# A change to a kernel

A Trainium2 kernel in raw Bass. Each change is traced through the code before it is run; then its result is given, and at the end why.

## The inputs

From the reference program:

~~~python
D_MODEL = 2048
BATCH = 1
SEQ = 256
DEPTH = 2
CHUNK = 64
N_MIXERS = 2
Q_BLOCK = 128
MLA_HEADS = 16
QK_NOPE = 128
QK_ROPE = 64
V_HEAD = 128
Q_LORA = 512
KV_LORA = 512
ROPE_THETA = 10000.0
MLA_QK = QK_NOPE + QK_ROPE
MLA_WIDTH = MLA_HEADS * V_HEAD
MLA_IN = Q_LORA + KV_LORA + QK_ROPE + MLA_WIDTH
ML_HEADS = 8
ML_QK = 128
ML_V = 256
ML_QK_WIDTH = ML_HEADS * ML_QK
ML_WIDTH = ML_HEADS * ML_V
CONV_W = 4
ML_IN = 2 * ML_QK_WIDTH + 2 * ML_WIDTH + 2 * ML_HEADS + ML_WIDTH
ALPHA = (2 * DEPTH) ** 0.25
BETA = (8 * DEPTH) ** -0.25
EPS = 1e-6
DEPTH_2 = 1
HEAD_DIM = 128
N_HEADS_A = D_MODEL // 256
N_KV_A = max(1, N_HEADS_A // 4)
N_HEADS_B = D_MODEL // 256
GRID_W = 64
NA_ROWS = 8
NA_COLS = 16
ROPE_AXIS_DIM = HEAD_DIM // 2
D_FF = -(-(8 * D_MODEL) // (3 * 256)) * 256
NORM_EPS = 1e-6
D_IN = sum(IN_SPLITS)
_drawn_inputs = setup_inputs
def setup_inputs(seed=0):
    out = dict(first_inputs(seed))
    for name, value in second_inputs(seed + 1).items():
        if name != "x":
            out[name + "_2"] = value
    return out
def setup_inputs(seed=0):
    import zlib
    import numpy as np
    out = dict(_drawn_inputs(seed))
    spreads = {}
    factors = {'mla_q_norm': 8.0,
     'mla_kv_norm': 8.0,
     'ml_conv_b': 8.0,
     'ml_head_norm': 8.0,
     'b_ada_2': 3.21,
     'norm1_w_2': 8.0,
     'q_norm_w_2': 8.0,
     'k_norm_w_2': 8.0,
     'nat_rpb_2': 8.0,
     'norm2_w_2': 3.644}
    for name, (base, spread) in spreads.items():
        noise = np.random.default_rng([zlib.crc32(name.encode()), seed]).standard_normal(out[name].shape)
        drawn = base * np.exp(spread * noise) if base else spread * noise
        out[name] = __import__('jax').numpy.asarray(drawn.astype(out[name].dtype))
    for name, factor in factors.items():
        out[name] = (out[name] * factor).astype(out[name].dtype)
    return out
~~~

## The kernel

This version passes the check below. Parts that the changes do not touch are left out, as marked.

~~~python
from contextlib import ExitStack
import concourse.bass as bass
from concourse import mybir
import numpy as np
ALU = mybir.AluOpType
ACT = mybir.ActivationFunctionType
AX_X = mybir.AxisListType.X
F32 = mybir.dt.float32
F32R = mybir.dt.float32r
I32 = mybir.dt.int32
P = 128
SEQ = 256
TOK = SEQ // P
D = 2048
KD = D // P
COLS = 1024
HALF = 512
RING = 4
EPS = 1e-6
NEG = -3.0e38
MLA_H, NOPE, ROPE, LORA = 16, 128, 64, 512
MLA_SCALE = float(NOPE + ROPE) ** -0.5
ALPHA = 4.0 ** 0.25
ML_H, ML_QK, ML_V = 8, 128, 256
ML_SCALE = float(ML_QK) ** -0.5
TAPS = 4
N_A, N_KV, HD = 8, 2, 128
GRID_W, NA_COLS, REL_R, REL_C = 64, 16, 6, 31
# ... lines 29 to 33 left out
for _name, _n in (("q_norm", 4), ("kv_norm", 4), ("ln_w0", 16), ("ln_b0", 16), ("head_norm", 16), ("conv_w", 64),
                  ("conv_b", 16), ("norm1", 16), ("norm2", 16), ("c", 16)):
# ... lines 36 to 38 left out
for _name, _n in (("ident", 128), ("inv_freq", 32), ("causal", 256), ("window", 64), ("toeplitz", 191),
                  ("cos", 128), ("sin", 128), ("select", 1024)):
    CONST[_name] = (sum(n for _, n in CONST.values()), _n)
N_CONST = sum(n for _, n in CONST.values())
B_C = 0
B_Z = B_C + 16
# ... lines 45 to 48 left out
B_MO = B_V + 8
B_CONV = B_MO + 32
B_VOZ = B_CONV + 32
B_LO = B_VOZ + 96
B_QA = B_LO + 32
B_KVA = B_QA + 16
B_QB = B_KVA + 8
B_KB = B_QB + 16
B_VB = B_KB + 16
B_MERGE = B_VB + 16
B_WO = B_MERGE + 96
B_FFN = B_WO + 32
# ... lines 61 to 82 stand in the diff
              "mlk": B_VOZ, "lo0": B_LO + 16, "lo1": B_QA, "qa": B_KVA, "kva": B_QB, "qb": B_KB, "kb": B_VB,
              "vb": B_MERGE, "wo0": B_WO + 16, "wo1": B_FFN, "down0": B_DOWN + KF, "down1": B_DOWN + 2 * KF}
for _n, _name in enumerate(("mv0", "mv1", "mo_0", "mo_1", "mz0", "mz1")):
    LAST_BLOCK[_name] = B_VOZ + 16 * (_n + 1)
for _q in range(2):
    for _name, _end in (("ga", 16), ("oa", 24), ("gb", 40), ("ob", 48)):
        LAST_BLOCK[f"{_name}{_q}"] = B_MERGE + 48 * _q + _end
# ... lines 90 to 97 stand in the diff
            "mo_0": 8, "mo_1": 9, "mz0": 10, "mz1": 11,
# ... lines 99 to 101 left out
def two_block_kernel(nc, positions, x, xT, pack, const, gate_b, qk_norm, rpbT, mla_w_in, mla_w_qb, mla_w_kvb,
# ... lines 103 to 106 left out
    with ExitStack() as ctx:
        def at(name, kb, shape, dt=F32):
            return nc.alloc_sbuf_tensor_at(name, shape, dt, offset=BASE + int(kb * K))
# ... lines 110 to 114 left out
        XH = at("XH", 48, [P, KD, SEQ], F32R)
        XL = at("XL", 64, [P, KD, SEQ], F32R)
# ... lines 117 to 122 left out
        small_raw = at("small_raw", 128, [P, KD, ROPE])
        small_hi = at("small_hi", 132, [P, KD, ROPE], F32R)
        small_lo = at("small_lo", 136, [P, KD, ROPE], F32R)
# ... lines 126 to 135 left out
        qrT = at("qrT", 184, [P, MLA_H // 2, SEQ])
        rope_tmp = at("rope_tmp", 128, [P, 2, HALF])
# ... lines 138 to 147 left out
        oz = at("oz", 176.5, [P, TOK, D])
# ... lines 149 to 155 stand in the diff
        qaT = at("qaT", 144, [P, N_A, SEQ])
# ... lines 157 to 164 left out
        kaT = at("kaT", 180, [P, N_KV, SEQ])
        na_bias = at("na_bias", 182, [P, GRID_W, N_A, REL_R])
# ... lines 167 to 175 left out
        tmp = at("tmp", 200, [P, COLS])
        ident = at("ident", 204, [P, P])
# ... lines 178 to 188 left out
        nmax2 = at("nmax2", 206.96875, [P, 32])
# ... lines 190 to 207 stand in the diff
        gF = at("gF", 132, [8, SEQ])
        gM = at("gM", 133, [8, SEQ])
        causal = at("causal", 134, [P, SEQ])
        G_col = at("G_col", 135, [P, TOK, ML_H])
# ... lines 212 to 224 stand in the diff
        block_done = sem("block_done")
        turn_done = sem("turn_done")
        tile_split = sem("tile_split")
        taps_done = sem("taps_done")
        product_done = sem("product_done")
        freed_sem = {"act": sem("act_freed"), "dve": sem("dve_freed"), "split": tile_split, "taps": taps_done,
# ... lines 231 to 237 left out
        def ev(name):
            if name not in events:
                events[name] = sem("e_" + name)
            return events[name]
        def att_sems(tag):
            return {n: sem(f"{tag}_{n}") for n in ("scored", "maxed", "exped", "turned", "copied", "summed", "scaled",
# ... lines 244 to 249 left out
            return pk[:, o:o + 1]
# ... lines 251 to 257 stand in the diff
        def landed(n, j):
# ... lines 259 to 261 left out
        def acc_part(u):
            vec, part = u // 4, (u % 4) * HALF
# ... lines 264 to 266 left out
        flat = "p a b -> p (a b)"
# ... lines 268 to 345 left out
        def _(pool):
            def load(name, dst, src):
                pool.dma_start(dst, src).then_inc(ev(name), 16)
            def cst(name, p0=0, p1=P):
                o, n = CONST[name]
                return const[p0:p1, o:o + n]
# ... lines 352 to 382 left out
            pool.wait_ge(*complete("qrT"))
            load("rows0", *bcast(row_w[:, :], ln_w[0:1, :]))
# ... lines 385 to 395 stand in the diff
            pool.wait_ge(M2["lo"], 16)
            load("rows1", *bcast(row_w[:, :], ln_w[1:2, :]))
            load("rows1", *bcast(row_b[:, :], ln_b[1:2, :]))
            load("tables2", cos2[:, :, :].rearrange(flat), cst("cos"))
# ... lines 400 to 411 stand in the diff
            init_acc(3, acc_g[:, :], 5 * D, D, 4)
            ada_units(12, N_UNITS)
            pool.wait_ge(*complete("ffn10"))
            load("final_row", *bcast(final_row[:, :], final_w))
        @block.scalar
        def _(act):
            own = [0]
            def link(ins):
                own[0] += 1
                ins.then_inc(s_act, 1)
                act.wait_ge(s_act, own[0])
# ... lines 423 to 430 left out
            def rest(n0, nb):
                c0 = landed(n0, 0)
                with act.Fori(1, nb // RING) as g:
                    for j in range(RING):
                        hi_block(RING * g + (n0 + j), j, 16 * g + c0)
            def turn(name):
                act.wait_ge(*complete(name))
                return grp(name)
            def each_tok(name, dst, func=None, scale=1.0, width=COLS, src=lambda ap: ap):
                turn(name)
                for tok in range(TOK):
                    if func is not None:
                        ins = nc.scalar.activation(dst(tok), src(T(name, tok, width)), func)
                    elif scale != 1.0:
                        ins = nc.scalar.mul(dst(tok), src(T(name, tok, width)), scale)
                    else:
                        ins = nc.scalar.copy(dst(tok), src(T(name, tok, width)))
                ins.then_inc(freed_sem["act"], 1)
            def whole(name, dst, scale=1.0, width=4 * HALF):
                g = turn(name)
                src = ps[:, g:g + width]
                (nc.scalar.mul(dst, src, scale) if scale != 1.0 else nc.scalar.copy(dst, src)) \
                    .then_inc(freed_sem["act"], 1)
            def operand_full(names, event, gain, shift):
                for n, name in enumerate(names):
# ... lines 456 to 466 stand in the diff
                        u = i - 2
# ... lines 468 to 472 left out
                        nc.scalar.copy(prT[:, u % 2, 0:nk], ps[:, b:b + nk]).then_inc(S["copied"], 1)
# ... lines 474 to 496 left out
            nc.scalar.activation(sin_t[:, :, :], rot[:, :, :], ACT.Sin).then_inc(ev("sincos"), 1)
            nc.scalar.activation(cos_t[:, :, :], ang[:, :, :], ACT.Sin).then_inc(ev("sincos"), 1)
            g = turn("c")
            for i in range(4):
                if i >= 2:
# ... lines 502 to 510 stand in the diff
            each_tok("z1", lambda t: z_tok[:, t, COLS:], ACT.Silu)
# ... lines 512 to 536 left out
            for q, name in enumerate(("mlq", "mlk")):
                first4((B_CONV + 16, B_VOZ)[q])
                g = turn(name)
                for k in range(8):
                    f = 8 * q + k
                    nc.scalar.activation(conv_tmp[:, k, :], ps[:, g + k * SEQ:g + (k + 1) * SEQ], ACT.Identity,
                                         scale=col("conv_w", 3 * 16 + f), bias=col("conv_b", f)) \
                      .then_inc(ev("last_tap"), 1)
                for k in range(8):
                    act.wait_ge(taps_done, 8 * q + k + 1)
# ... lines 547 to 555 stand in the diff
                each_tok(name, lambda t: mv[:, t, 4 * q:4 * q + 4, 0:ML_V],
                         src=lambda ap: ap.rearrange("p (h e) -> p h e", e=ML_V))
# ... lines 558 to 560 left out
            nc.scalar.activation(ge[:, :], ge[:, :], ACT.Ln, bias=1.0).then_inc(ev("log1p"), 1)
# ... lines 562 to 599 left out
# ... lines 600 to 605 stand in the diff
                  .then_inc(ev("x_squares"), 1)
            whole("g1", g_row[:, :])
            act.wait_ge(freed_sem["dve"], FREED["ada1"][1])
# ... lines 609 to 669 left out
            def ffn_out(p, parity):
# ... lines 671 to 677 stand in the diff
                nc.scalar.copy(dst, tmp[:, :].rearrange("p (k t) -> p k t", k=4)).then_inc(ev("ffn_hi"), 1)
# ... lines 679 to 700 left out
        def _(dve):
            own = [0]
            def mark(ins):
                own[0] += 1
                ins.then_inc(s_dve, 1)
                return own[0]
            def after(n):
                dve.wait_ge(s_dve, n)
            def link(ins):
                after(mark(ins))
# ... lines 711 to 727 left out
            def rest(n0, nb, name=None, hooks=()):
                if name not in ADA_UNIT and not hooks:
                    with dve.Fori(1, nb // RING) as g:
                        for j in range(RING):
                            lo_block(RING * g + (n0 + j), j)
                    return
                k = 0
                for b in range(nb - RING):
                    lo_block(n0 + RING + b, b % RING)
                    while name in ADA_UNIT and k * (nb - RING) < 16 * (b + 1):
                        ada_block(ADA_UNIT[name], k)
                        k += 1
                    if b < len(hooks):
                        hooks[b]()
            def turn(name):
                dve.wait_ge(*complete(name))
                return grp(name)
            def free(ins):
                ins.then_inc(freed_sem["dve"], 1)
# ... lines 747 to 755 left out
            def rotate(out1, out2, x1, x2, c, s, t1, t2):
                mark(nc.vector.tensor_tensor(t1, x1, c, ALU.mult))
                link(nc.vector.tensor_tensor(t2, x2, s, ALU.mult))
                link(nc.vector.tensor_tensor(out1, t1, t2, ALU.subtract))
                mark(nc.vector.tensor_tensor(t1, x1, s, ALU.mult))
                link(nc.vector.tensor_tensor(t2, x2, c, ALU.mult))
                return nc.vector.tensor_tensor(out2, t1, t2, ALU.add)
# ... lines 763 to 771 left out
            def standardise(freed):
# ... lines 773 to 781 left out
                for tok in range(TOK):
# ... lines 783 to 794 stand in the diff
# ... lines 795 to 863 left out
            nc.vector.tensor_tensor(small_lo[:, :, :], small_raw[:, :, :], small_hi[:, :, :].bitcast(F32),
                                    ALU.subtract).then_inc(ev("small_lo"), 1)
# ... lines 866 to 869 left out
            for i in range(4):
# ... lines 871 to 887 stand in the diff
                nc.vector.scalar_tensor_tensor(out=CL[:, k, :], in0=ps[:, g + k * SEQ:g + (k + 1) * SEQ],
                                               scalar=col("q_norm", k) if k < 4 else col("kv_norm", k - 4),
                                               in1=CH[:, k, :].bitcast(F32), op0=ALU.mult, op1=ALU.subtract) \
                  .then_inc(tile_split, 1)
# ... lines 892 to 926 left out
                def do():
                    tok = i // 2
                    if i == 0:
                        dve.wait_ge(ev("rows0"), 32)
                        dve.wait_ge(*complete("x1Tb"))
                    if i % 2:
                        dve.wait_ge(ev("x1_rows"), i)
                    nc.vector.tensor_tensor(X[:, tok, :], X[:, tok, :], (row_b if i % 2 else row_w)[:, :],
                                            ALU.add if i % 2 else ALU.mult).then_inc(ev("x1_rows"), 1)
# ... lines 936 to 939 left out
            for q, name in enumerate(("mlq", "mlk")):
# ... lines 941 to 943 left out
                for s in range(1, TAPS):
                    for k in range(8):
# ... lines 946 to 954 left out
                        ins.then_inc(taps_done, 1) if s == TAPS - 1 else mark(ins)
# ... lines 956 to 973 stand in the diff
# ... lines 974 to 1058 left out
            residual("lo0", 0)
# ... lines 1060 to 1065 stand in the diff
            for tok in range(TOK):
                link(nc.vector.tensor_tensor(X[:, tok, :], X[:, tok, :], row_w[:, :], ALU.mult))
                nc.vector.tensor_tensor(X[:, tok, :], X[:, tok, :], row_b[:, :], ALU.add).then_inc(ev("x2_rows"), 1)
# ... lines 1069 to 1096 left out
                def gain():
                    link(nc.vector.tensor_tensor(x, x, qkn[:, which, :].unsqueeze(1).broadcast_to([P, heads, HD]),
                                                 ALU.mult))
# ... lines 1100 to 1132 left out
            rest(B_QB, 16, "qb", [wait_tables] + steps[0:10])
            first4(B_KB)
# ... lines 1135 to 1158 stand in the diff
                    i0 = 2 - 2 * blk
# ... lines 1160 to 1230 left out
            def ffn_blocks(p, g0, g1):
# ... lines 1232 to 1236 left out
                else:
# ... lines 1238 to 1244 stand in the diff
                dve.wait_ge(ev("ffn_hi"), p + 1)
                sl = (slice(None), slice(4 * p, 4 * p + 4) if isinstance(p, int) else bass.ds(4 * p, 4), slice(None))
                nc.vector.tensor_tensor(FL[sl], tmp[:, :].rearrange("p (k t) -> p k t", k=4), FH[sl].bitcast(F32),
                                        ALU.subtract).then_inc(ev("ffn_lo"), 1)
# ... lines 1249 to 1273 left out
        @block.tensor
# ... lines 1275 to 1283 stand in the diff
                ins.then_inc(turn_done, 1)
            def token_major(name, n0, nb, H, L, need=None, width=COLS, per_block=1, close=True):
                g = start(name)
                for b in range(nb):
                    j = b % RING
                    pe.wait_ge(lo_ready, n0 + b + 1)
                    for sub in range(per_block):
                        k = b * per_block + sub
                        if need is not None:
                            pe.wait_ge(*need(k))
                        for tok in range(TOK):
                            xh, xl = (m[:, k, tok * P:(tok + 1) * P] for m in (H, L))
                            for x, w, first in ((xh, hi, k == 0), (xh, lo, False), (xl, hi, False)):
                                for c in range(COLS // per_block // HALF):
                                    o = g + (2 * tok + c) * HALF
                                    c0 = (sub + c) * HALF
                                    ins = mm(ps[:, o:o + HALF], x, w[:, j, c0:c0 + HALF], start=first,
                                             stop=(k == nb * per_block - 1 and x is xl), skip_group_check=True)
                    ins.then_inc(block_done, 1)
            def feature_block(g, k, j, H, L, first, last):
                for m in range(8):
                    for w, x, lead in ((hi, H, True), (hi, L, False), (lo, H, False)):
                        o = g + m * SEQ
# ... lines 1307 to 1318 stand in the diff
                    with pe.Fori(1, nb // RING) as gg:
# ... lines 1320 to 1338 stand in the diff
                for o, src in tiles:
# ... lines 1340 to 1386 left out
                        ins.then_inc(S["backed"], 1)
# ... lines 1388 to 1396 stand in the diff
            token_major("qr", B_QR, 4, CH, CL)
# ... lines 1398 to 1416 left out
            token_major("mo1", B_MO + 16, 16, XH, XL)
# ... lines 1418 to 1434 stand in the diff
            pe.wait_ge(ev("exp_m"), 1)
# ... lines 1436 to 1484 left out
            def ada_columns(name, units):
                g = start(name)
                pe.wait_ge(ada_used, 16 * units)
                for vec in range(2):
                    for k in range(KD):
                        o = g + 16 * vec + k
                        ins = mm(ps[:, o:o + 1], acc_s[:, vec, k * P:(k + 1) * P], ones[:, 0:1], start=True, stop=True,
                                 skip_group_check=True)
                done(ins)
            def ada_row(name, units):
                g = start(name)
                pe.wait_ge(ada_used, 16 * units)
                for n in range(4):
# ... lines 1498 to 1509 stand in the diff
            token_major("vb", B_VB, 16, XH, XL)
# ... lines 1511 to 1527 stand in the diff
                t = slice(blk * P, (blk + 1) * P)
# ... lines 1529 to 1542 left out
            pe.wait_ge(freed_sem["dve"], FREED["ob1"][1])
            transposes("mTa", operand_tiles(merged, 0))
            transposes("mTb", operand_tiles(merged, 8))
            token_major("wo0", B_WO, 16, XH, XL, lambda k: (tile_split, SPLIT_BASE["mTa"] + k // 2 + 1))
            token_major("wo1", B_WO + 16, 16, XH, XL)
            ada_columns("ada2", 20)
# ... lines 1549 to 1563 stand in the diff
                            feature_block(g, RING * kg + j, j, lambda k: XH[:, bass.ds(k, 1), :].rearrange(flat),
                                          lambda k: XL[:, bass.ds(k, 1), :].rearrange(flat), False, True)
                four(0, True)
# ... lines 1567 to 1574 stand in the diff
                    ffn_pass(2 * i + (1 + s), 1 - s)
# ... lines 1576 to 1578 left out
def shape_constants():
    c = np.zeros((P, N_CONST), np.float32)
    def put(name, value, rows=P):
        o, n = CONST[name]
        c[:rows, o:o + n] = np.asarray(value, np.float32).reshape(rows, n)
    put("ident", np.eye(P))
    put("inv_freq", np.tile(10000.0 ** (-np.arange(0, ROPE, 2) / ROPE), (P, 1)))
    p, t = np.arange(P)[:, None], np.arange(SEQ)[None]
    put("causal", np.where(p <= t, 0.0, NEG))
    qc, kc = (np.arange(P) % GRID_W)[:, None], np.arange(GRID_W)[None]
    start = np.clip(qc - NA_COLS // 2, 0, GRID_W - NA_COLS)
    put("window", np.where((kc >= start) & (kc < start + NA_COLS), 0.0, NEG))
    toep = np.zeros((64, 191))
# ... lines 1592 to 1598 stand in the diff
                          (tok % GRID_W).astype(np.float32)[:, None] * inv], axis=1).astype(np.float64)
# ... lines 1600 to 1604 left out
def kernel(**inputs):
# ... lines 1606 to 1614 left out
    args = {
        "positions": i["positions"].reshape(TOK, P).T, "x": i["x"], "xT": i["x"][0].T,
        "pack": np.concatenate([pack[n] for n in PACK], axis=1), "const": shape_constants(),
        "gate_b": i["ml_gate_b"].reshape(2, ML_H).T,
        "qk_norm": np.concatenate([i["q_norm_w_2"], i["k_norm_w_2"]], axis=0),
        "rpbT": i["nat_rpb_2"][0].transpose(2, 0, 1),
        "mla_w_in": i["mla_w_in"], "mla_w_qb": i["mla_w_qb"], "mla_w_kvb": i["mla_w_kvb"], "mla_w_out": i["mla_w_out"],
# ... lines 1622 to 1638 left out
~~~

## The check

Each version is built for the chip and then run in the instruction-level simulator with its race detector on. The run must end, and the outputs must be finite and agree with the reference within bounds. A version can fail by a data race, a semaphore race, a deadlock, NaN or inf, wrong values, a read of memory that it has not written, or a refusal by the build. The simulator fills memory that was never written with NaN and refuses most reads of bytes that still belong to an earlier tile. The race detector takes semaphore waits and drains, with what follows from them, as order. Queue order serves between TensorE's matmuls and transposes, except in the row-tile case below; on another engine it does not order a compute instruction's write after an earlier compute instruction's read, whatever the distance. It also counts as data races, when nothing orders them, two engines on one PSUM bank and 32-partition quadrant, reads included; two matmuls from different row tiles of one tiling mode into one bank and quadrant; and two Pool instructions in which different Q7 cores both read or both write the same 16 partitions, the cores being counted from each operand's start partition. A wait on an engine's compute instruction covers its earlier compute instructions. Most reads of SBUF or PSUM bytes last written under another tensor's name are refused, padding included.

## Change 1, to the kernel above

~~~diff
--- before.py
+++ after.py
@@ -61,22 +61,27 @@
 B_DOWN = B_FFN + 16 * FFN_PASSES
 N_BLOCKS = B_DOWN + 2 * KF
 TURN_PLAN = (
-    "c:dve kr:act z0:act z1:act cT:split8 qn0:act qn1:act qr:act kn0:dve kn1:dve v0:act v1:act qrT:act krT:act "
-    "mo0:dve mo1:dve x1Ta:split8 x1Tb:split8 mlq:taps8 mlk:taps8 gates:act mv0:act gT:dve mv1:act mo_0:act mo_1:act "
-    "mz0:act mz1:act lo0:dve lo1:dve ada1:dve g1:act hTa:split8 hTb:split8 qa:act kva:act qb:act kb:act vb:act "
-    "qaT:act kaT:act biasa:dve biasb:dve ga0:act oa0:dve gb0:act ob0:dve ga1:act oa1:dve gb1:act ob1:dve "
-    "mTa:split4 mTb:split4 wo0:dve wo1:dve ada2:dve h2Ta:split8 h2Tb:split8").split() \
+    "c:dve kr:act krt@1:act z0@0:act z1@1:act cT:split8 qn0:act qn1:act qr:act kn0:dve kn1:dve v0:act v1:act qrT:act krT:act "
+    "mo0:dve mo1:dve x1Ta:split4 x1Tb:split4 mlq:taps8 mlk:taps8 gates:dve mv0:act mv1:act mo_0:act mo_1:act "
+    "mz0:act mz1:act lo0@0:dve lo1:dve biasa:act biasb:act ada1:dve g1:act hTa:split4 hTb:split4 qa:act kva:act qb:act kb:act vb:act "
+    "qaT:act kaT:act ga0:act oa0:dve gb0:act ob0:dve ga1:act oa1:dve gb1:act ob1:dve "
+    "mTa:split4 mTb:split4 wo0:dve wo1:dve ada2:dve h2Ta:split4 h2Tb:split4").split() \
     + [f"ffn{i}:product1" for i in range(FFN_PASSES)] + ["g2:act", "down0:dve", "down1:dve"]
-TURN = {}
+GROUP = {}
+LAST_IN_GROUP = {}
 FREED = {}
 SPLIT_BASE = {}
 _total = {"act": 0, "dve": 0, "split": 0, "taps": 0, "product": 0}
-for _t, _entry in enumerate(TURN_PLAN):
+_group, _last = 1, {0: None, 1: None}
+for _entry in TURN_PLAN:
     _name, _who = _entry.split(":")
+    _name, _, _at = _name.partition("@")
+    _group = int(_at) if _at else 1 - _group
+    GROUP[_name], LAST_IN_GROUP[_name] = _group, _last[_group]
+    _last[_group] = _name
     _kind = _who.rstrip("0123456789")
     SPLIT_BASE[_name] = _total[_kind]
     _total[_kind] += int(_who[len(_kind):] or 1)
-    TURN[_name] = _t
     FREED[_name] = (_kind, _total[_kind])
 LAST_BLOCK = {"c": B_Z, "z0": B_Z + 16, "z1": B_QN, "qn0": B_QN + 4, "qn1": B_QR, "qr": B_KN, "kn0": B_KN + 4,
               "kn1": B_V, "v0": B_V + 4, "v1": B_MO, "mo0": B_MO + 16, "mo1": B_CONV, "mlq": B_CONV + 16,
@@ -90,8 +95,7 @@
 for _p in range(FFN_PASSES):
     LAST_BLOCK[f"ffn{_p}"] = B_FFN + 16 * (_p + 1)
 TURN_COUNT = {}
-for _entry in TURN_PLAN:
-    _name = _entry.split(":")[0]
+for _name in GROUP:
     if _name not in LAST_BLOCK:
         TURN_COUNT[_name] = len(TURN_COUNT) + 1
 ADA_UNIT = {"z0": 0, "z1": 1, "mo0": 2, "mo1": 3, "mlq": 4, "mlk": 5, "mv0": 6, "mv1": 7,
@@ -149,7 +153,7 @@
         z_tmp = at("z_tmp", 136, [P, TOK, COLS])
         decay = at("decay", 192.5, [P, 2, 384])
         select = at("select", 195.5, [8, ML_H, P])
-        h_norm = at("h_norm", 144, [P, TOK, D])
+        h_norm = at("h_norm", 160, [P, TOK, D])
         qa_tok = at("qa_tok", 128, [P, TOK, N_A, HD])
         yaL = at("yaL", 128, [P, N_A, SEQ], F32R)
         g_row = at("g_row", 136, [P, D])
@@ -190,18 +194,18 @@
         rsum2 = at("rsum2", 207.09375, [P, 32])
         rinv2 = at("rinv2", 207.21875, [P, 32])
         kr_tok = at("kr_tok", 104, [P, TOK, ROPE])
+        krf = at("krf", 106.5, [ROPE, SEQ])
         krr_tok = at("krr_tok", 104.5, [P, TOK, 2, ROPE])
         krT = at("krT", 105.5, [P, SEQ])
-        ang = at("ang", 106.5, [P, TOK, 32])
-        rot = at("rot", 106.75, [P, TOK, 32])
-        turns_n = at("turns_n", 107, [P, TOK, 32])
-        cos_t = at("cos_t", 107.25, [P, TOK, 32])
-        sin_t = at("sin_t", 107.5, [P, TOK, 32])
-        pos_i = at("pos_i", 107.75, [P, TOK], I32)
-        pos_f = at("pos_f", 107.78125, [P, TOK])
-        inv_freq = at("inv_freq", 107.8125, [P, 32])
-        gate_tok = at("gate_tok", 128, [P, TOK, 16])
-        gate_bias = at("gate_bias", 128.25, [8, 2])
+        ang = at("ang", 107.5, [P, TOK, 32])
+        rot = at("rot", 107.75, [P, TOK, 32])
+        turns_n = at("turns_n", 108, [P, TOK, 32])
+        cos_t = at("cos_t", 108.25, [P, TOK, 32])
+        sin_t = at("sin_t", 108.5, [P, TOK, 32])
+        pos_i = at("pos_i", 108.75, [P, TOK], I32)
+        pos_f = at("pos_f", 108.78125, [P, TOK])
+        inv_freq = at("inv_freq", 108.8125, [P, 32])
+        gate_bias = at("gate_bias", 128.25, [64, 1])
         gi = at("gi", 129, [8, SEQ])
         gf = at("gf", 130, [8, SEQ])
         ge = at("ge", 131, [8, SEQ])
@@ -212,13 +216,15 @@
         E_col = at("E_col", 135.0625, [P, TOK, ML_H])
         dens = at("dens", 135.125, [P, 16])
         dinv = at("dinv", 135.1875, [P, 16])
-        cos2 = at("cos2", 188, [P, TOK, HD // 2])
-        sin2 = at("sin2", 188.5, [P, TOK, HD // 2])
-        qkn = at("qkn", 189, [P, 2, HD])
+        cos2 = at("cos2", 144, [P, TOK, HD // 2])
+        sin2 = at("sin2", 144.5, [P, TOK, HD // 2])
+        qkn = at("qkn", 145, [P, 2, HD])
         window = at("window", 195.25, [P, GRID_W])
-        toep = at("toep", 194, [64, 191])
-        rel = at("rel", 195, [64, N_A, REL_R])
-        rope2 = at("rope2", 190, [P, 2, HALF])
+        toep = at("toep", 194, [P, 191])
+        toep_r = at("toep_r", 195.5, [P, 191], F32R)
+        rel = at("rel", 195, [P, N_A, REL_R])
+        rel_parts = at("rel_parts", 196.5, [P, N_A, REL_R], F32R)
+        rope2 = at("rope2", 146, [P, 2, HALF])
         ps = ctx.enter_context(nc.psum_tensor("ps", [P, 8 * HALF], F32))
         w_landed = [sem(f"w_landed{i}") for i in range(RING)]
         hi_ready, lo_ready = sem("hi_ready"), sem("lo_ready")
@@ -251,7 +257,7 @@
         def complete(name):
             return (block_done, LAST_BLOCK[name]) if name in LAST_BLOCK else (turn_done, TURN_COUNT[name])
         def grp(name):
-            return (TURN[name] % 2) * 4 * HALF
+            return GROUP[name] * 4 * HALF
         def T(name, tok, w=COLS):
             g = grp(name) + tok * 2 * HALF
             return ps[:, g:g + w]
@@ -385,11 +391,14 @@
             load("rows0", *bcast(row_b[:, :], ln_b[0:1, :]))
             ada_units(4, 5)
             pool.wait_ge(ev("x1_rows"), 4)
-            load("small2", small_raw[:, :, 0:16], ml_w_in[0][:, 6144:6160].rearrange("(k p) n -> p k n", p=P))
+            for half in range(2):
+                load("small2", small_raw[:, :, 32 * half:32 * half + 8],
+                     ml_w_in[0][:, 6144 + 8 * half:6152 + 8 * half].rearrange("(k p) n -> p k n", p=P))
             init_acc(1, acc_g[:, :], 2 * D, D, 2)
             ada_units(5, 6)
             pool.wait_ge(*complete("gates"))
-            load("gate_bias", gate_bias[:, :], gate_b)
+            for half in range(2):
+                load("gate_bias", gate_bias[32 * half:32 * half + 8, :], gate_b[:, half:half + 1])
             load("causal", causal[:, :], cst("causal"))
             load("select", select[:, :, :].rearrange(flat), cst("select", 0, 8))
             ada_units(6, 12)
@@ -400,12 +409,13 @@
             load("tables2", sin2[:, :, :].rearrange(flat), cst("sin"))
             load("tables2", qkn[:, 0, :], qk_norm[0:1, :].partition_broadcast(P))
             load("tables2", qkn[:, 1, :], qk_norm[1:2, :].partition_broadcast(P))
-            load("toep", toep[:, :], cst("toeplitz", 0, 64))
+            load("toep", toep[:, :], cst("toeplitz"))
             load("window", window[:, :], cst("window"))
             nc.gpsimd.memset(rel[:, :, :], 0.0).then_inc(ev("rel_zero"), 1)
             pool.wait_ge(ev("rel_zero"), 1)
-            load("rel", rel[0:31, :, :], rpbT[:, :, 5:11])
-            load("rel", rel[32:63, :, :], rpbT[:, :, 4:10])
+            for part in range(2):
+                load("rel", rel[64 * part:64 * part + 31, :, :], rpbT[:, :, 5:11])
+                load("rel", rel[64 * part + 32:64 * part + 63, :, :], rpbT[:, :, 4:10])
             pool.wait_ge(*complete("ada1"))
             init_acc(2, acc_s[:, :, :].rearrange(flat), 3 * D, 2 * D, 3)
             pool.wait_ge(*complete("g1"))
@@ -456,11 +466,13 @@
                     g = turn(name)
                     for k in range(8):
                         kk = 8 * n + k
-                        if kk >= 4:
-                            act.wait_ge(tile_split, SPLIT_BASE[names[0]] + kk - 3)
-                        nc.scalar.activation(tmp[:, (kk % 4) * SEQ:(kk % 4 + 1) * SEQ],
-                                             ps[:, g + k * SEQ:g + (k + 1) * SEQ], ACT.Identity,
-                                             scale=gain(kk), bias=shift(kk)).then_inc(ev(event), 1)
+                        if kk >= 4 and kk % 2 == 0:
+                            act.wait_ge(tile_split, SPLIT_BASE[names[0]] + kk // 2 - 1)
+                        ins = nc.scalar.activation(tmp[:, (kk % 4) * SEQ:(kk % 4 + 1) * SEQ],
+                                                   ps[:, g + k * SEQ:g + (k + 1) * SEQ], ACT.Identity,
+                                                   scale=gain(kk), bias=shift(kk))
+                        if kk % 2:
+                            ins.then_inc(ev(event), 1)
             def attention(S, units, pr, prT, nm, rs, keys, H):
                 for i in range(units + 6):
                     if 2 <= i < units + 2:
@@ -502,9 +514,11 @@
                     act.wait_ge(ev("c_squares"), i - 1)
                 nc.scalar.activation(tmp[:, (i % 2) * HALF:(i % 2 + 1) * HALF], ps[:, g + i * HALF:g + (i + 1) * HALF],
                                      ACT.Square, accum_out=ss[:, i:i + 1]).then_inc(ev("c_squares"), 1)
-            each_tok("kr", lambda t: kr_tok[:, t, :], width=ROPE)
+            act.wait_ge(*complete("kr"))
+            nc.scalar.copy(krf[:, :], ps[0:ROPE, grp("kr"):grp("kr") + SEQ]).then_inc(freed_sem["act"], 1)
             rest(B_Z, 16)
             first4(B_Z + 16)
+            each_tok("krt", lambda t: kr_tok[:, t, :], width=ROPE)
             each_tok("z0", lambda t: z_tok[:, t, 0:COLS], ACT.Silu)
             rest(B_Z + 16, 16)
             first4(B_QN)
@@ -547,9 +561,8 @@
                     nc.scalar.activation(qkT[:, k, q, :], conv_tmp[:, k, :], ACT.Silu).then_inc(ev("qk"), 1)
                 if q == 0:
                     rest(B_CONV + 16, 16)
-                    act.wait_ge(ev("small2"), 16)
-                    nc.scalar.copy(small_hi[:, :, 0:16], small_raw[:, :, 0:16]).then_inc(ev("small_hi"), 1)
-            each_tok("gates", lambda t: gate_tok[:, t, :], width=16)
+                    act.wait_ge(ev("small2"), 32)
+                    nc.scalar.copy(small_hi[:, :, :], small_raw[:, :, :]).then_inc(ev("small_hi"), 1)
             rest(B_VOZ, 16)
             first4(B_VOZ + 16)
             def v_out(name, q):
@@ -600,6 +613,18 @@
             first4(B_LO + 16)
             rest(B_LO + 16, 16)
             first4(B_QA)
+            act.wait_ge(ev("toep"), 16)
+            nc.scalar.copy(toep_r[:, :], toep[:, :]).then_inc(ev("toep_r"), 1)
+            act.wait_ge(ev("rel"), 64)
+            nc.scalar.copy(rel_parts[:, :, :], rel[:, :, :]).then_inc(ev("rel_hi"), 1)
+            for name, kc0, kc1 in (("biasa", 0, 40), ("biasb", 40, GRID_W)):
+                g = turn(name)
+                for c0 in range(kc0, kc1, 10):
+                    n = min(10, kc1 - c0)
+                    o = g + (c0 - kc0) // 10 * HALF
+                    ins = nc.scalar.copy(na_bias[:, c0:c0 + n].rearrange("p c h i -> p (c h i)"),
+                                         ps[:, o:o + n * N_A * REL_R])
+                ins.then_inc(freed_sem["act"], 1)
             for tok in range(TOK):
                 act.wait_ge(ev("x2_rows"), tok + 1)
                 nc.scalar.activation(h_norm[:, tok, :], X[:, tok, :], ACT.Square, accum_out=ss[:, tok:tok + 1]) \
@@ -671,7 +696,7 @@
                 act.wait_ge(block_done, 16 * p + (B_FFN + 16))
                 if not isinstance(p, int) or p > 0:
                     act.wait_ge(ev("ffn_lo"), p)
-                g = ((TURN["ffn0"] + parity) % 2) * 4 * HALF
+                g = ((GROUP["ffn0"] + parity) % 2) * 4 * HALF
                 nc.scalar.activation(tmp[:, :], ps[:, g:g + COLS], ACT.Silu).then_inc(ev("ffn_silu"), 1)
                 act.wait_ge(product_done, p + 1)
                 dst = FH[:, 4 * p:4 * p + 4, :] if isinstance(p, int) else FH[:, bass.ds(4 * p, 4), :]
@@ -783,12 +808,12 @@
                     nc.vector.tensor_scalar(X[:, tok, :], X[:, tok, :], mvar[:, tok, 0:1], ry[:, tok:tok + 1],
                                             ALU.subtract, ALU.mult).then_inc(ev("normed"), 1)
             def split_operand(first, event):
-                for k in range(KD):
-                    src = tmp[:, (k % 4) * SEQ:(k % 4 + 1) * SEQ]
-                    dve.wait_ge(ev(event), k + 1)
-                    link(nc.vector.tensor_copy(XH[:, k, :], src))
-                    nc.vector.tensor_tensor(XL[:, k, :], src, XH[:, k, :].bitcast(F32), ALU.subtract) \
-                      .then_inc(tile_split, 1)
+                for k in range(0, KD, 2):
+                    src = tmp[:, (k % 4) * SEQ:(k % 4 + 2) * SEQ]
+                    h, l = (m[:, k:k + 2, :].rearrange(flat) for m in (XH, XL))
+                    dve.wait_ge(ev(event), k // 2 + 1)
+                    link(nc.vector.tensor_copy(h, src))
+                    nc.vector.tensor_tensor(l, src, h.bitcast(F32), ALU.subtract).then_inc(tile_split, 1)
             def attention(S, units, nm, rs, ri, yt, keys, prepare, gate, H, L):
                 inverse = {}
                 for i in range(units + 6):
@@ -871,17 +896,17 @@
                 ins = nc.vector.tensor_scalar(c_tok[:, i // 2, (i % 2) * LORA:(i % 2 + 1) * LORA],
                                               ps[:, g + i * HALF:g + (i + 1) * HALF], ry[:, i:i + 1], None, ALU.mult)
             free(ins)
-            dve.wait_ge(ev("sincos"), 2)
-            dve.wait_ge(freed_sem["act"], FREED["kr"][1])
-            t1, t2 = (rope_tmp[:, i, 0:64].rearrange("p (a b) -> p a b", a=TOK) for i in range(2))
-            link(rotate(krr_tok[:, :, 0, 0:32], krr_tok[:, :, 0, 32:64], kr_tok[:, :, 0:32], kr_tok[:, :, 32:64],
-                        cos_t[:, :, :], sin_t[:, :, :], t1, t2))
-            nc.vector.tensor_copy(krr_tok[:, :, 1, :], krr_tok[:, :, 0, :]).then_inc(ev("k_roped"), 1)
             dve.wait_ge(ev("c_act"), 1)
             rest(B_Z, 16, "z0")
             first4(B_Z + 16)
             rest(B_Z + 16, 16, "z1")
             first4(B_QN)
+            dve.wait_ge(ev("sincos"), 2)
+            dve.wait_ge(freed_sem["act"], FREED["krt"][1])
+            t1, t2 = (rope_tmp[:, i, 0:64].rearrange("p (a b) -> p a b", a=TOK) for i in range(2))
+            link(rotate(krr_tok[:, :, 0, 0:32], krr_tok[:, :, 0, 32:64], kr_tok[:, :, 0:32], kr_tok[:, :, 32:64],
+                        cos_t[:, :, :], sin_t[:, :, :], t1, t2))
+            nc.vector.tensor_copy(krr_tok[:, :, 1, :], krr_tok[:, :, 0, :]).then_inc(ev("k_roped"), 1)
             g = turn("cT")
             for k in range(8):
                 dve.wait_ge(ev("c_hi"), (k | 1) + 1)
@@ -956,18 +981,18 @@
                 if q == 0:
                     rest(B_CONV + 16, 16, "mlk")
                     dve.wait_ge(ev("small_hi"), 2)
-                    nc.vector.tensor_tensor(small_lo[:, :, 0:16], small_raw[:, :, 0:16],
-                                            small_hi[:, :, 0:16].bitcast(F32), ALU.subtract) \
+                    nc.vector.tensor_tensor(small_lo[:, :, :], small_raw[:, :, :], small_hi[:, :, :].bitcast(F32),
+                                            ALU.subtract) \
                       .then_inc(ev("small_lo"), 1)
             for tok in range(TOK):
                 n_last = mark(nc.vector.memset(mv[:, tok, :, ML_V:ML_V + 1], 1.0))
             rest(B_VOZ, 16, "mv0")
             first4(B_VOZ + 16)
-            g = turn("gT")
-            dve.wait_ge(ev("gate_bias"), 16)
-            mark(nc.vector.tensor_scalar(gi[:, :], ps[0:8, g:g + SEQ], gate_bias[:, 0:1], None, ALU.add))
-            free(nc.vector.tensor_scalar(gf[:, :], ps[0:8, g + HALF:g + HALF + SEQ], gate_bias[:, 1:2], None, ALU.add))
-            dve.wait_ge(freed_sem["dve"], FREED["gT"][1])
+            g = turn("gates")
+            dve.wait_ge(ev("gate_bias"), 32)
+            mark(nc.vector.tensor_scalar(gi[:, :], ps[0:8, g:g + SEQ], gate_bias[0:8, :], None, ALU.add))
+            free(nc.vector.tensor_scalar(gf[:, :], ps[32:40, g:g + SEQ], gate_bias[32:40, :], None, ALU.add))
+            dve.wait_ge(freed_sem["dve"], FREED["gates"][1])
             link(nc.vector.tensor_scalar(ge[:, :], gf[:, :], -1.0, None, ALU.mult))
             nc.vector.tensor_tensor(ge[:, :], ge[:, :], gf[:, :], ALU.min).then_inc(ev("neg_abs"), 1)
             link(nc.vector.memset(gM[:, :], 1.0))
@@ -1060,6 +1085,9 @@
             rest(B_LO + 16, 16)
             first4(B_QA)
             residual("lo1", 1)
+            dve.wait_ge(ev("rel_hi"), 1)
+            nc.vector.tensor_tensor(rel_parts[64:, :, :], rel[64:, :, :], rel_parts[64:, :, :].bitcast(F32),
+                                    ALU.subtract).then_inc(ev("rel_parts"), 1)
             standardise(FREED["lo1"][1])
             dve.wait_ge(ev("normed"), 4)
             dve.wait_ge(ev("rows1"), 32)
@@ -1135,24 +1163,19 @@
             wait_kva()
             rest(B_KB, 16, "kb", steps[10:22])
             first4(B_VB)
-            rest(B_VB, 16, "vb", steps[22:])
+            def add_window(c0, c1):
+                def do():
+                    if c0 == 0:
+                        dve.wait_ge(ev("window"), 16)
+                        dve.wait_ge(freed_sem["act"], FREED["biasb"][1])
+                    v = na_bias[:, c0:c1].rearrange("p c h i -> p c (h i)")
+                    mark(nc.vector.tensor_tensor(
+                        v, v, window[:, c0:c1].unsqueeze(2).broadcast_to([P, c1 - c0, N_A * REL_R]), ALU.add))
+                return do
+            rest(B_VB, 16, "vb", steps[22:] + [add_window(16 * i, 16 * i + 16) for i in range(4)])
             first4(B_MERGE)
-            dve.wait_ge(ev("window"), 16)
+            after(own[0])
             dve.wait_ge(ev("qk_roped"), 4)
-            for name, kc0, kc1 in (("biasa", 0, 40), ("biasb", 40, GRID_W)):
-                g = turn(name)
-                for c0 in range(kc0, kc1, 10):
-                    n = min(10, kc1 - c0)
-                    o = g + (c0 - kc0) // 10 * HALF
-                    ins = nc.vector.tensor_tensor(
-                        na_bias[:, c0:c0 + n].rearrange("p c h i -> p c (h i)"),
-                        ps[:, o:o + n * N_A * REL_R].rearrange("p (c x) -> p c x", c=n),
-                        window[:, c0:c0 + n].unsqueeze(2).broadcast_to([P, n, N_A * REL_R]), ALU.add)
-                    if c0 + 10 < kc1:
-                        mark(ins)
-                free(ins)
-            after(own[0])
-            dve.wait_ge(freed_sem["dve"], FREED["biasb"][1])
             def add_bias(u, b, nk):
                 if u >= 16:
                     h, blk = (u - 16) // 2, u % 2
@@ -1238,7 +1261,7 @@
                     with dve.Fori(g0, g1) as g:
                         four(g)
             def ffn_out(p, parity):
-                g = ((TURN["ffn0"] + parity) % 2) * 4 * HALF
+                g = ((GROUP["ffn0"] + parity) % 2) * 4 * HALF
                 dve.wait_ge(ev("ffn_silu"), p + 1)
                 nc.vector.tensor_tensor(tmp[:, :], tmp[:, :], ps[:, g + COLS:g + 2 * COLS], ALU.mult) \
                   .then_inc(product_done, 1)
@@ -1275,9 +1298,8 @@
         def _(pe):
             mm = nc.tensor.matmul
             def start(name):
-                t = TURN[name]
-                if t >= 2:
-                    kind, n = FREED[TURN_PLAN[t - 2].split(":")[0]]
+                if LAST_IN_GROUP[name] is not None:
+                    kind, n = FREED[LAST_IN_GROUP[name]]
                     pe.wait_ge(freed_sem[kind], n)
                 return grp(name)
             def done(ins):
@@ -1307,12 +1329,12 @@
                         ins = mm(ps[:, o:o + SEQ], w[:, j, m * P:(m + 1) * P], x(k),
                                  start=first and lead and m % 2 == 0, stop=last and w is lo, skip_group_check=True)
                 ins.then_inc(block_done, 1)
-            def feature_major(name, n0, nb, H, L, need=None):
+            def feature_major(name, n0, nb, H, L, need=None, per=1):
                 g = start(name)
                 for j in range(RING):
                     pe.wait_ge(lo_ready, n0 + j + 1)
                     if need is not None:
-                        pe.wait_ge(need[0], need[1] + j + 1)
+                        pe.wait_ge(need[0], need[1] + j // per + 1)
                     feature_block(g, j, j, lambda k: H[:, k, :], lambda k: L[:, k, :], j == 0,
                                   nb == RING and j == RING - 1)
                 if nb > RING:
@@ -1320,19 +1342,16 @@
                         for j in range(RING):
                             pe.wait_ge(lo_ready, RING * gg + (n0 + j + 1))
                             if need is not None:
-                                pe.wait_ge(need[0], RING * gg + (need[1] + j + 1))
+                                pe.wait_ge(need[0], RING // per * gg + (need[1] + j // per + 1))
                             feature_block(g, RING * gg + j, j, lambda k: H[:, bass.ds(k, 1), :].rearrange(flat),
                                           lambda k: L[:, bass.ds(k, 1), :].rearrange(flat), False, True)
             def small_linear(name, n, count):
                 g = start(name)
                 pe.wait_ge(ev("small_lo"), count)
-                for tok in range(TOK):
-                    for k in range(KD):
-                        o = g + 2 * tok * HALF
-                        for x, w in ((XH, small_hi), (XH, small_lo), (XL, small_hi)):
-                            ins = mm(ps[:, o:o + n], x[:, k, tok * P:(tok + 1) * P], w[:, k, 0:n],
-                                     start=(k == 0 and x is XH and w is small_hi), stop=(k == KD - 1 and x is XL),
-                                     skip_group_check=True)
+                for k in range(KD):
+                    for w, x in ((small_hi, XH), (small_hi, XL), (small_lo, XH)):
+                        ins = mm(ps[0:n, g:g + SEQ], w[:, k, 0:n], x[:, k, :], start=(k == 0 and w is small_hi and x is XH),
+                                 stop=(k == KD - 1 and w is small_lo), skip_group_check=True)
                 done(ins)
             def transposes(name, tiles):
                 g = start(name)
@@ -1388,9 +1407,15 @@
             pe.wait_ge(ev("ones"), 1)
             token_major("c", B_C, 16, XH, XL, lambda k: (ev("x_lo"), k // 4 + 1))
             small_linear("kr", ROPE, 1)
-            for q in range(2):
-                token_major(f"z{q}", B_Z + 16 * q, 16, XH, XL)
+            token_major("z0", B_Z, 16, XH, XL)
+            g = start("krt")
             pe.wait_ge(ev("ident"), 16)
+            pe.wait_ge(freed_sem["act"], FREED["kr"][1])
+            for tok in range(TOK):
+                ins = nc.tensor.transpose(ps[:, g + 2 * tok * HALF:g + 2 * tok * HALF + ROPE],
+                                          krf[:, tok * P:(tok + 1) * P], ident[0:ROPE, 0:ROPE])
+            done(ins)
+            token_major("z1", B_Z + 16, 16, XH, XL)
             transposes("cT", operand_tiles(c_tok, 0))
             for q in range(2):
                 feature_major(f"qn{q}", B_QN + 4 * q, 4, CH, CL, (tile_split, 0))
@@ -1418,17 +1443,10 @@
             pe.wait_ge(ev("normed"), 2)
             transposes("x1Ta", operand_tiles(X, 0))
             transposes("x1Tb", operand_tiles(X, 8))
-            feature_major("mlq", B_CONV, 16, XH, XL, (tile_split, SPLIT_BASE["x1Ta"]))
+            feature_major("mlq", B_CONV, 16, XH, XL, (tile_split, SPLIT_BASE["x1Ta"]), 2)
             feature_major("mlk", B_CONV + 16, 16, XH, XL)
-            small_linear("gates", 16, 2)
+            small_linear("gates", 40, 2)
             token_major("mv0", B_VOZ, 16, XH, XL)
-            g = start("gT")
-            pe.wait_ge(freed_sem["act"], FREED["gates"][1])
-            for half in range(2):
-                for tok in range(TOK):
-                    o = g + half * HALF + tok * P
-                    ins = nc.tensor.transpose(ps[0:8, o:o + P], gate_tok[:, tok, 8 * half:8 * half + 8], ident[:, :])
-            done(ins)
             for n, name in enumerate(("mv1", "mo_0", "mo_1", "mz0", "mz1")):
                 token_major(name, B_VOZ + 16 * (n + 1), 16, XH, XL)
             pe.wait_ge(freed_sem["act"], FREED["mz1"][1])
@@ -1498,12 +1516,22 @@
                     ins = mm(ps[:, g + n * HALF:g + (n + 1) * HALF], ones[:, :], acc_g[:, n * HALF:(n + 1) * HALF],
                              start=True, stop=True, skip_group_check=True)
                 done(ins)
+            pe.wait_ge(ev("toep_r"), 1)
+            pe.wait_ge(ev("rel_parts"), 1)
+            for name, kc0, kc1 in (("biasa", 0, 40), ("biasb", 40, GRID_W)):
+                g = start(name)
+                for kc in range(kc0, kc1):
+                    o = g + (kc - kc0) // 10 * HALF + (kc - kc0) % 10 * N_A * REL_R
+                    c0 = GRID_W - 1 - kc
+                    ins = mm(ps[:, o:o + N_A * REL_R], toep_r[:, c0:c0 + P],
+                             rel_parts[:, :, :].rearrange(flat), start=True, stop=True, skip_group_check=True)
+                done(ins)
             ada_columns("ada1", 8)
             ada_row("g1", 12)
             pe.wait_ge(ev("h_normed"), 2)
             transposes("hTa", operand_tiles(h_norm, 0))
             transposes("hTb", operand_tiles(h_norm, 8))
-            token_major("qa", B_QA, 16, XH, XL, lambda k: (tile_split, SPLIT_BASE["hTa"] + k + 1))
+            token_major("qa", B_QA, 16, XH, XL, lambda k: (tile_split, SPLIT_BASE["hTa"] + k // 2 + 1))
             token_major("kva", B_KVA, 8, XH, XL, per_block=2)
             feature_major("qb", B_QB, 16, XH, XL)
             feature_major("kb", B_KB, 16, XH, XL)
@@ -1511,17 +1539,6 @@
             pe.wait_ge(ev("qk_roped"), 4)
             transposes("qaT", [(h * SEQ + tok * P, qa_tok[:, tok, h, :]) for h in range(N_A) for tok in range(TOK)])
             transposes("kaT", [(h * SEQ + tok * P, kva_tok[:, tok, h, :]) for h in range(N_KV) for tok in range(TOK)])
-            pe.wait_ge(ev("toep"), 16)
-            pe.wait_ge(ev("rel"), 32)
-            for name, kc0, kc1 in (("biasa", 0, 40), ("biasb", 40, GRID_W)):
-                g = start(name)
-                for kc in range(kc0, kc1):
-                    o = g + (kc - kc0) // 10 * HALF + (kc - kc0) % 10 * N_A * REL_R
-                    c0 = GRID_W - 1 - kc
-                    ins = mm(ps[:, o:o + N_A * REL_R], toep[:, c0:c0 + P],
-                             rel[:, :, :].rearrange(flat), start=True, stop=True, skip_group_check=True)
-                done(ins)
-            pe.wait_ge(freed_sem["dve"], FREED["biasb"][1])
             pe.wait_ge(freed_sem["act"], FREED["kaT"][1])
             def blk_operands(u):
                 h, blk = (u % 16) // 2, u % 2
@@ -1549,15 +1566,17 @@
             pe.wait_ge(ev("h_normed"), 4)
             transposes("h2Ta", operand_tiles(h_norm, 0))
             transposes("h2Tb", operand_tiles(h_norm, 8))
-            def ffn_pass(p, parity, need=None):
-                g = ((TURN["ffn0"] + parity) % 2) * 4 * HALF
-                if need is None:
+            def ffn_pass(p, parity, freed=None, tiles=None):
+                g = ((GROUP["ffn0"] + parity) % 2) * 4 * HALF
+                if freed is None:
                     pe.wait_ge(product_done, p - 1)
                 else:
-                    pe.wait_ge(*need)
+                    pe.wait_ge(tile_split, freed)
                 def four(kg, static):
                     for j in range(RING):
                         pe.wait_ge(lo_ready, 16 * p + (RING * kg + (B_FFN + j + 1)))
+                        if tiles is not None:
+                            pe.wait_ge(tile_split, 2 * kg + (tiles + j // 2 + 1))
                         if static:
                             feature_block(g, j, j, lambda k: XH[:, k, :], lambda k: XL[:, k, :], j == 0, False)
                         else:
@@ -1567,8 +1586,8 @@
                 with pe.Fori(1, KD // RING) as kg:
                     four(kg, False)
             base = SPLIT_BASE["h2Ta"]
-            ffn_pass(0, 0, (tile_split, base + KD))
-            ffn_pass(1, 1, (tile_split, base + KD))
+            ffn_pass(0, 0, base + 4, base)
+            ffn_pass(1, 1, base + 8)
             ffn_pass(2, 0)
             with pe.Fori(1, (FFN_PASSES - 1) // 2) as i:
                 for s in range(2):
@@ -1592,7 +1611,7 @@
     for half in range(2):
         for j in range(REL_C):
             toep[32 * half + j, GRID_W * half + 78 - j] = 1.0
-    put("toeplitz", toep, 64)
+    put("toeplitz", np.tile(toep, (2, 1)))
     inv = (np.float32(10000.0) ** (-np.arange(0, HD // 2, 2, dtype=np.float32) / (HD // 2))).astype(np.float32)
     tok = np.arange(SEQ)
     ang = np.concatenate([(tok // GRID_W).astype(np.float32)[:, None] * inv,
~~~

### Trace

1. Hunks in order.
 - Turn plan: adds `krt`, drops `gT`, moves `biasa`/`biasb` to just before `ada1` under act, makes `gates` dve, changes split8 to split4; `GROUP` and `LAST_IN_GROUP` replace `TURN`.
 - Addresses: `h_norm` to 160; `krf` new at 106.5; `ang`..`inv_freq` up 1 KiB; `gate_tok` gone; `gate_bias` [64,1]; `cos2`, `sin2`, `qkn`, `rope2` to 144..150; `toep`, `rel` get 128 rows; `toep_r`, `rel_parts` new.
 - Pool: `small2` becomes two loads of 8 columns, at 0 and 32; two `gate_bias` loads; `toep` 128 rows; four `rel` loads.
 - Act: operand pairs; `kr` copied to `krf`; `krt`; whole `small_hi` copy; `toep_r`, `rel_parts` and `na_bias` copies.
 - DVE: split in pairs; k-rope moved later; whole `small_lo`; gates read at partitions 0 and 32; `rel_parts` low half; `add_window` hooks.
 - PE: `start` by group; `per` argument; transposed `small_linear`; `krt` transposes; bias matmuls in F32R, moved; `ffn_pass` waits.
 - Constants: `toeplitz` tiled twice.

2. Groups. `_group` starts at 1, so c=0, kr=1, krt=1, z0=0, z1=1, cT=0, qn0=1, qn1=0, and so on to mlq=0, mlk=1, gates=0, mv0=1, mv1=0, mo_0=1, mo_1=0, mz0=1, mz1=0, lo0=0, lo1=1, biasa=0, biasb=1, ada1=0. From `ga0` on, group 1 as before. `start("lo0")` waits on mz1's act count, `start("biasa")` on lo0's dve count, `start("krt")` on kr's act count. Each is the true last user of that half of PSUM among the turns.

3. Do cumulative counts follow each engine's order? Act frees kr, krt, z0, z1 in that code order. DVE frees mo1, gates, lo0, lo1. PE does kr, z0, krt's `done`, z1, cT; turn counts are kr 1, krt 2, cT 3. The order agrees, and gT's `done` left together with its plan entry.

4. `krt`. `krf` is [64,256], written from `ps[0:ROPE, ...]`; PE waits on `FREED["kr"]` before `nc.tensor.transpose(... krf[:, tok * P:(tok + 1) * P], ident[0:ROPE, 0:ROPE])`, output [128,64] at g + 1024·tok, which is where `T("krt", tok, ROPE)` reads. `krf` ends at 107.5 where `ang` begins; `inv_freq` ends at 108.9375. The neighbour above that is in a line left out.

5. Paired splits. Act at kk=4 waits base+1, which is pair 0 finished; at kk=14 it waits base+6, which is pair 5, the user of the same slots as pair 7. DVE at k=0 waits event 1, posted with kk=1. `mlq` with `per=2` at gg=1, j=0 waits base+3, which covers tiles 4 and 5. At gg=3, j=3: 6+1+1 = 8, the whole of `x1Ta` plus `x1Tb`. `ffn_pass(0, 0, base + 4, base)` first waits for h2Ta's four pairs, which frees group 0, then pair by pair. These counts hold.

6. Now the small weights for the gates. Pool loads
 `small_raw[:, :, 32 * half:32 * half + 8]`
 for half 0 and 1, so per k only columns 0..7 and 32..39 are written. Then act executes
 `nc.scalar.copy(small_hi[:, :, :], small_raw[:, :, :])`
 over all 64 columns, where the removed line read just the 16 that were loaded. Who wrote columns 8..31 and 40..63?

7. Under the name `small_raw`, the earlier `kr` weights filled them; the kr product uses all 64 columns. If nothing touched those bytes in between, the read would be stale but legal. The addresses answer that: `small_raw = at("small_raw", 128, [P, KD, ROPE])` is 16·64·4 = 4096 bytes, 128..132. `rope_tmp = at("rope_tmp", 128, [P, 2, HALF])` is 2·512·4 = 4096 bytes, 128..132. They are the same bytes.

8. Is `rope_tmp` written between? The k-rope takes `t1, t2 = (rope_tmp[:, i, 0:64]...)`, and `rotate` writes `t1` and `t2` with `tensor_tensor`. `t1` covers bytes 0..255 of the region, which is `small_raw` k=0, columns 0..63. `t2` covers bytes 2048..2303, which is k=8, columns 0..63. This runs before `cT`; it comes after the kr weights were split, since kr's product had to finish for `krt` to be copied.

9. Could a later `small_raw` write cover them? Pool's `small2` follows `pool.wait_ge(ev("x1_rows"), 4)`, well after the rope, and writes 0..7 and 32..39 only. For k=0 that leaves bytes 32..127 and 160..255 last written as `rope_tmp`, or by some other tenant of the region in an unprinted line. The Pool lines around the load show no fill of `small_raw`. Act waits `ev("small2")` at 32, so both loads have landed, then reads those bytes. This read, of bytes last written under another tensor's name, is refused. DVE's whole-tensor `small_lo` subtraction would repeat the same read.

10. Does the use matter? `small_linear("gates", 40, 2)` takes columns 0..39, and outputs 8..31 are never read, so the values alone would be harmless. The refusal arises at the copy, however, not at the result.

11. Gate arithmetic otherwise: `ps[32:40, g:g + SEQ]` with `gate_bias[32:40, :]`, one PSUM tensor input, output at partitions 0..7; bias loads count 2·16 = 32. Within one feature-major group there is one start in the bank, so no other group's written-bits are cleared.

12. Bias matmuls. `rel` is zeroed on 128 rows, then four loads (64) fill rows 0..30, 32..62, 64..94, 96..126. `rel_parts` is rounded everywhere by act, then DVE replaces rows 64.. with the remainder after `rel_hi`. Columns 63−kc .. 63−kc+127 stay within 191. Ten blocks of 48 are 480 words, inside one bank. Act copies to `na_bias` after `turn`. `na_bias` (182..194) crosses `oz` (176.5..192.5), but `toep` is loaded after `M2["lo"]` at 16, so the chain comes after the gating. `toep_r` at 195.5 lies on `select`, again behind that wait.

13. `add_window` hooks: 12 hook places exist in `rest(B_VB, 16, ...)`; how many `steps[22:]` are is left out, so whether all four hooks fit is not shown. `after(own[0])` closes those that run before `add_bias`.

14. Weighing. The certain fault is the whole-tensor `small_raw` copy, on every schedule: bytes of k=0 and k=8 carry another tensor's writes. It falls in the `mlq` phase, before the bias hunks, the hooks and the moved `h_norm`. No earlier printed hunk shows a fault. The forecast is a refused read of another tensor's bytes at that act copy.

Verdict before the run: it reads memory that it has not written, or goes out of bounds (chance of passing: 7 in 100).

### Result

The version was refused by the build.

~~~text
ValueError: Your last dimension for in_gate_b_dram ap.ap=[[2, 8]] isn't contiguous! This results in O(n) DMAs for 1 element each. Fix or silence with `dma_start(..., allow_slow_non_contiguous=True)` or `with nc.allow_non_contiguous_dma(reason=...)`, which add [1, 1] padding
  line 1655, in kernel: two_block_kernel(nc, *aps)
  line 351, in two_block_kernel: @block.gpsimd
  line 401, in _: load("gate_bias", gate_bias[32 * half:32 * half + 8, :], gate_b[:, half:half + 1])
  line 354, in load: pool.dma_start(dst, src).then_inc(ev(name), 16)
~~~

## Trying a fix

The build refuses the DRAM source of `gate_bias`. The host passes `gate_b` as `[8, 2]`, so `gate_b[:, half:half + 1]` takes eight elements two apart, the message's `[[2, 8]]`. The removed load took all of `gate_b`, which is contiguous. The repair is to keep a contiguous source and still put the second bias at partitions 32..39. A `[64, 2]` `gate_bias`, loaded whole at both places and read by column, does so without changing the host's layout. The other printed loads keep contiguous last dimensions. Steps 6 to 9 show a second fault behind this one: the full `small_hi` copy reads columns of `small_raw` last written under another tensor's name. `small_linear` takes 40 columns, so the gap needs defined values. A Pool memset before both loads supplies them.

~~~diff
--- before.py
+++ after.py
@@ -206,5 +206,5 @@
         pos_f = at("pos_f", 108.78125, [P, TOK])
         inv_freq = at("inv_freq", 108.8125, [P, 32])
-        gate_bias = at("gate_bias", 128.25, [64, 1])
+        gate_bias = at("gate_bias", 128.25, [64, 2])
         gi = at("gi", 129, [8, SEQ])
         gf = at("gf", 130, [8, SEQ])
@@ -392,4 +392,6 @@
             ada_units(4, 5)
             pool.wait_ge(ev("x1_rows"), 4)
+            nc.gpsimd.memset(small_raw[:, :, :], 0.0).then_inc(ev("small_zero"), 1)
+            pool.wait_ge(ev("small_zero"), 1)
             for half in range(2):
                 load("small2", small_raw[:, :, 32 * half:32 * half + 8],
@@ -399,5 +401,5 @@
             pool.wait_ge(*complete("gates"))
             for half in range(2):
-                load("gate_bias", gate_bias[32 * half:32 * half + 8, :], gate_b[:, half:half + 1])
+                load("gate_bias", gate_bias[32 * half:32 * half + 8, :], gate_b)
             load("causal", causal[:, :], cst("causal"))
             load("select", select[:, :, :].rearrange(flat), cst("select", 0, 8))
@@ -991,6 +993,6 @@
             g = turn("gates")
             dve.wait_ge(ev("gate_bias"), 32)
-            mark(nc.vector.tensor_scalar(gi[:, :], ps[0:8, g:g + SEQ], gate_bias[0:8, :], None, ALU.add))
-            free(nc.vector.tensor_scalar(gf[:, :], ps[32:40, g:g + SEQ], gate_bias[32:40, :], None, ALU.add))
+            mark(nc.vector.tensor_scalar(gi[:, :], ps[0:8, g:g + SEQ], gate_bias[0:8, 0:1], None, ALU.add))
+            free(nc.vector.tensor_scalar(gf[:, :], ps[32:40, g:g + SEQ], gate_bias[32:40, 1:2], None, ALU.add))
             dve.wait_ge(freed_sem["dve"], FREED["gates"][1])
             link(nc.vector.tensor_scalar(ge[:, :], gf[:, :], -1.0, None, ALU.mult))
~~~

Both bias loads now read contiguous rows, and the count stays 32. `gate_bias` grows to eight bytes per partition, well below `gi` at 129. The memset follows `x1_rows` at 4, hence the rope, and its own wait orders the two loads after it, so the whole `small_raw` is defined. It needs one more semaphore. The remaining risk is a further fault in the moved tensors, the bias matmuls or lines left out. Chance of passing: 66 in 100.

The patched version passed the check.

The run confirms that the build takes the whole `gate_b` at both places and that the values agree; the patched version was not run on a chip. The patch cures the fault, and each load now brings a bias column that is not read. The host's `.T` is another place to mend. The "second fault" was never run: no run tested the `small_raw` memset alone, so the need for it is traced, not proven.

## Why change 1 failed

The rule comes from the message: in this raw Bass kernel the builder refuses a DMA whose last dimension is not contiguous unless it is told to allow it. The Trainium skill's DMA page describes the cost, one descriptor per element for a strided last dimension, and advises rearranging. Before the change one load brought both columns, and the two biases were picked apart only in SBUF.

On a chip. The build refuses this version, so no program exists and nothing reaches a chip.

The trace in hindsight. Step 11 went wrong. It passed the gate bias with "bias loads count 2·16 = 32", checking the semaphore count but not the source pattern. Step 14's "No earlier printed hunk shows a fault" is therefore false: a refusal while building precedes any read in the simulator. Its forecast, a refused read at the act copy, and the verdict drawn from it are not what the run gave: the build stopped at Pool's `gate_bias` load.

Steps 6 to 10 named a second place, the whole `small_raw` copy. Its address arithmetic is right, and columns 8 to 31 and 40 to 63 are not loaded, but its outcome in this version was not run. The patched version does not have it: it clears the whole of `small_raw` by memset and waits on `small_zero` before the two loads, so the copy and the subtraction keep all 64 columns.

To carry over. When a load is cut into column slices, write out the step and count of the DRAM source from the host's layout and check that the last dimension is contiguous or allowed on purpose, before counting semaphores. A slice of several adjacent columns keeps a step of one, as in the `small2` loads, while a slice of one column leaves the row step as the last one; a builder refusal comes ahead of any fault at run time.
